# A change to a kernel

A Trainium2 kernel in raw Bass. Each change is traced through the code before it is run; then its result is given, and at the end why.

## The inputs

From the reference program:

~~~python
D_MODEL = 1024
BATCH = 1
SEQ = 256
DEPTH = 2
N_META = 16
N_HEADS = 16
N_KV_HEADS = 4
HEAD_DIM = 64
GQA_GROUP = N_HEADS // N_KV_HEADS
WINDOW = 128
BLOCK = 128
FRONT_PAD = (-N_META) % BLOCK
POOL_WINDOWS = (2, 4, 8, 16)
N_POOL_GROUPS = len(POOL_WINDOWS)
POOL_GROUP_DIM = D_MODEL // 8
POOL_DIM = N_POOL_GROUPS * POOL_GROUP_DIM
Q_DIM = N_HEADS * HEAD_DIM
KV_DIM = N_KV_HEADS * HEAD_DIM
IN_COLS = POOL_DIM + Q_DIM + 2 * KV_DIM + 2 * D_MODEL
SPLITS = [POOL_DIM, POOL_DIM + Q_DIM, POOL_DIM + Q_DIM + KV_DIM,
          POOL_DIM + Q_DIM + 2 * KV_DIM, POOL_DIM + Q_DIM + 2 * KV_DIM + D_MODEL]
D_FF = ((8 * D_MODEL // 3 + 127) // 128) * 128
RMS_EPS = 1e-6
NEG_INF = -1e30
FFN1_PRE, FFN1_POST, MIX_PRE, MIX_POST, FFN2_PRE, FFN2_POST = range(6)
kernel_name = "hybrid_pool_swa_gated_macaron"
_drawn_inputs = setup_inputs
def setup_inputs(seed: int = 0) -> dict:
    key = jax.random.key(seed)
    ks = jax.random.split(key, 13)
    nrm = lambda k, shape, fan_in: jax.random.normal(k, shape, jnp.float32) * (fan_in ** -0.5)
    x = jax.random.normal(ks[0], (BATCH, SEQ, D_MODEL), jnp.float32)
    meta_tokens = jax.random.normal(ks[1], (N_META, D_MODEL), jnp.float32)
    norm_g = 1.0 + 0.05 * jax.random.normal(ks[2], (DEPTH, 6, D_MODEL), jnp.float32)
    ffn_w_in = nrm(ks[3], (DEPTH, 2, D_MODEL, 2 * D_FF), D_MODEL)
    ffn_w_out = nrm(ks[4], (DEPTH, 2, D_FF, D_MODEL), D_FF)
    w_in = nrm(ks[5], (DEPTH, D_MODEL, IN_COLS), D_MODEL)
    pool_w_grp = nrm(ks[6], (DEPTH, N_POOL_GROUPS, POOL_GROUP_DIM, POOL_GROUP_DIM), POOL_GROUP_DIM)
    pool_scale = 1.0 + 0.05 * jax.random.normal(ks[7], (DEPTH, POOL_DIM), jnp.float32)
    w_pool_proj = nrm(ks[8], (DEPTH, POOL_DIM, D_MODEL), POOL_DIM)
    sinks = 0.5 * jax.random.normal(ks[9], (DEPTH, N_HEADS), jnp.float32)
    w_attn_proj = nrm(ks[10], (DEPTH, Q_DIM, D_MODEL), Q_DIM)
    w_o = nrm(ks[11], (DEPTH, D_MODEL, D_MODEL), D_MODEL)
    return {"x": x, "meta_tokens": meta_tokens, "norm_g": norm_g,
            "ffn_w_in": ffn_w_in, "ffn_w_out": ffn_w_out, "w_in": w_in,
            "pool_w_grp": pool_w_grp, "pool_scale": pool_scale,
            "w_pool_proj": w_pool_proj, "sinks": sinks,
            "w_attn_proj": w_attn_proj, "w_o": w_o}
def setup_inputs(seed=0):
    import zlib
    import numpy as np
    out = dict(_drawn_inputs(seed))
    spreads = {}
    factors = {'sinks': 5.523}
    for name, (base, spread) in spreads.items():
        noise = np.random.default_rng([zlib.crc32(name.encode()), seed]).standard_normal(out[name].shape)
        drawn = base * np.exp(spread * noise) if base else spread * noise
        out[name] = __import__('jax').numpy.asarray(drawn.astype(out[name].dtype))
    for name, factor in factors.items():
        out[name] = (out[name] * factor).astype(out[name].dtype)
    return out
~~~

## The kernel

This version passes the check below. Parts that the changes do not touch are left out, as marked.

~~~python
from contextlib import ExitStack
import numpy as np
import concourse.bass as bass
from concourse import mybir
F32 = mybir.dt.float32
F32R = mybir.dt.float32r
ALU = mybir.AluOpType
ACT = mybir.ActivationFunctionType
AX_X = mybir.AxisListType.X
ds = bass.ds
P = 128
D = 1024
SEQ = 256
META = 16
T = META + SEQ
DEPTH = 2
HEADS, KV_HEADS, DH = 16, 4, 64
WINDOW = 128
POOL_WINDOWS = (2, 4, 8, 16)
GROUPS = len(POOL_WINDOWS)
POOL_DIM = GROUPS * P
Q_DIM = HEADS * DH
KV_DIM = KV_HEADS * DH
# ... lines 24 to 31 left out
B1, B2 = slice(META, META + P), slice(META + P, T)
BAND = T + META + P
FAR = 1e33
PAD = POOL_WINDOWS[-1]
# ... lines 36 to 42 left out
T_KV, T_Q, T_POOL, T_GATE, T_PP, T_AP, T_WO = 52, 56, 64, 68, 84, 92, 100
TILES = 160
# ... lines 45 to 47 left out
FFN_LAG = 8
TR0 = FFN_LAG - 4
# ... lines 50 to 52 left out
def head_at(i):
    tile, side = divmod(i, 2)
    group, t = divmod(tile, 4)
    return 8 * group + 4 * side + t
def kv_at(i):
    tile, side = divmod(i, 2)
    return 2 * (tile // 4) + side
def unit_k(u):
# ... lines 61 to 63 left out
    return GROUPS if U_PP <= u < U_AP else KD
# ... lines 65 to 70 left out
def trunk(nc, x, meta_tokens, norm_g, ffn_w_in, ffn_w_out, w_in, pool_w_grp, pool_scale, w_pool_proj,
          sinks, w_attn_proj, w_o, geometry, out):
    with ExitStack() as ctx:
        def sb(name, shape, dt=F32):
            return ctx.enter_context(nc.sbuf_tensor(name, shape, dt))
        def sem(name):
            return ctx.enter_context(nc.semaphore(name))
        raw = sb("raw", [P, RING, KD * UW])
        w_hi = sb("w_hi", [P, RING, KD * UW], F32R)
        w_lo = sb("w_lo", [P, RING, KD * UW], F32R)
        h = sb("h", [P, KD, T])
        x_hi = sb("x_hi", [P, KD, T], F32R)
        x_lo = sb("x_lo", [P, KD, T], F32R)
        y = sb("y", [P, KD, T])
        sq = sb("sq", [P, 2, T])
        acc = sb("acc", [P, T])
        r = sb("r", [P, T])
        tmp = sb("tmp", [P, 2, PAD + T])
        var = sb("var", [P, 4])
        rt = sb("rt", [P, 4])
        half = sb("half", [P, 4])
        ident = sb("ident", [P, P])
        ones = sb("ones", [P, 1])
        g_all = sb("g_all", [P, DEPTH * NORMS * KD + DEPTH * GROUPS])
        g_cur = sb("g_cur", [P, NORMS * KD])
        g_next = sb("g_next", [P, KD])
# ... lines 97 to 115 stand in the diff
        arena = sb("arena", [P, arena_bytes // 4])
        base = nc.sbuf_base - arena_bytes
        def place(items):
            at, placed = base, []
            for name, shape, dt in items:
                placed.append(nc.alloc_sbuf_tensor_at(name, shape, dt, offset=at))
# ... lines 122 to 130 stand in the diff
        first_x = gates[:, 0:8, :].rearrange("p a t -> p (a t)")[:, 0:2 * D].rearrange("p (b d) -> p b d", b=2)
        first_meta = gates[0:META, 8:12, :].rearrange("p a t -> p (a t)")[:, 0:D]
        n_rows = DEPTH * NORMS * KD + DEPTH * GROUPS
        first_rows = gates[0:n_rows, 12, 0:P]
        out_sb = gates[:, 0:8, :].rearrange("p a t -> p (a t)")[:, 0:2 * D].rearrange("p (b d) -> p b d", b=2)
        bank = [ctx.enter_context(nc.psum_tensor(f"bank{b}", [P, 512], F32)) for b in range(8)]
        score_bank = (bank[2], bank[3])
        pT_bank, pTm_bank, o_bank, small = bank[4], bank[5], bank[6], bank[7]
        warm = o_bank
        S_SUM, S_BC = 0, 128
        inputs_in = sem("inputs_in")
        geo_in = sem("geo_in")
        raw_landed = [sem(f"raw_landed{s}") for s in range(RING)]
        w_grp_in = sem("w_grp_in")
        out_stored = sem("out_stored")
        consts = sem("consts")
# ... lines 147 to 150 left out
        tile_read = sem("tile_read")
        layer_consts = sem("layer_consts")
        first_T = sem("first_T")
        rows_read = sem("rows_read")
        h_ready = sem("h_ready")
        t_ready = sem("t_ready")
        xhi_ready = sem("xhi_ready")
        xlo_ready = sem("xlo_ready")
        sq_done = sem("sq_done")
        acc_done = sem("acc_done")
        ssq_done = sem("ssq_done")
        var_ready = sem("var_ready")
        rt_ready = sem("rt_ready")
        bcast_done = sem("bcast_done")
        r_ready = sem("r_ready")
        silu_done = sem("silu_done")
# ... lines 167 to 172 stand in the diff
        s0_step = sem("s0_step")
        s0_exp = sem("s0_exp")
        score_done = sem("score_done")
        biased = sem("biased")
        row_max = sem("row_max")
        neg_max = sem("neg_max")
        exp_done = sem("exp_done")
        den_ready = sem("den_ready")
        inv_ready = sem("inv_ready")
        p_ready = sem("p_ready")
        pT_done = sem("pT_done")
        pT_ready = sem("pT_ready")
        o_done = sem("o_done")
# ... lines 186 to 198 left out
        def split_parts(u, halves=False):
# ... lines 200 to 203 left out
            from_raw = raw[:, s, :].rearrange("p (k s t c) -> p t k s c", s=2, t=2, c=DH)
            to_hi, to_lo = (w[:, s, :].rearrange("p (k t s c) -> p t k s c", s=2, t=2, c=DH) for w in (w_hi, w_lo))
            return [(from_raw[:, t], to_hi[:, t], to_lo[:, t]) for t in range(2)]
        block = ctx.enter_context(nc.Block())
        WIN_STEPS = sum(g + 2 for g in range(GROUPS))
        @block.sync
        def _(sp):
# ... lines 211 to 238 left out
            with sp.Fori(0, DEPTH) as l:
# ... lines 240 to 242 left out
                v0, g0 = k0 + KV_DIM, k0 + 2 * KV_DIM
                for u in range(U_K, U_PP):
# ... lines 245 to 249 left out
                    if U_Q <= u < U_POOL:
                        c = q0 + (8 * ((u - U_Q) // 2) + 2 * ((u - U_Q) % 2)) * DH
                        to = raw[:, u % RING, :].rearrange("p (k s c) -> p k s c", s=2, c=P)
                        for side in range(2):
                            load(u, w[:, :, c + side * 4 * DH:c + side * 4 * DH + P], to[:, :, side, :])
# ... lines 255 to 263 left out
                for m in range(4):
# ... lines 265 to 267 left out
                    for g in range(2):
                        for side in range(2):
                            load(u, wa[g, side, :, :, m * UW:(m + 1) * UW], to[side * DH:(side + 1) * DH, g])
# ... lines 271 to 275 left out
            for half_d in range(2):
                for b in range(2):
# ... lines 278 to 281 left out
                    c = slice(half_d * (D // 2), (half_d + 1) * (D // 2))
# ... lines 283 to 285 left out
        def _(pe):
# ... lines 287 to 291 left out
            def products(ps, w, a_hi, a_lo, start, stop, t0):
                pe.matmul(ps[:, t0:T], w[0], a_hi[:, t0:T], start=start, stop=False)
                pe.matmul(ps[:, t0:T], w[0], a_lo[:, t0:T], start=False, stop=False)
                return pe.matmul(ps[:, t0:T], w[1], a_hi[:, t0:T], start=False, stop=stop)
            def unit_split(u, l, more=0):
                pe.wait_ge(lo_done, l * UNITS + u + RING + 1 + more)
            def tile_free(t, l, lag, more=0):
                pe.wait_ge(tile_read, l * TILES + t - lag + 1 + TR0 + more)
            def deep_pair(u, l, a_hi, a_lo, operand_ready, extra=None, t=None, t0=0):
                unit_split(u, l)
                unit_split(u + 1, l)
                for k in range(KD):
                    operand_ready(k)
                    for c in range(4):
# ... lines 306 to 309 left out
                        last = products(bank[c], weights(u + c // 2, k, c % 2), a_hi[:, k, :], a_lo[:, k, :],
                                        k == 0, k == KD - 1, t0)
                        if k == KD - 1:
                            last.then_inc(first_done if c % 2 == 0 else unit_done, 1)
            def unit_tile(u, l, mt, b, nk, a_hi, a_lo, t0=0):
                for k in range(nk):
                    last = products(bank[b], weights(u, k, mt), a_hi[:, k, :], a_lo[:, k, :], k == 0, k == nk - 1, t0)
                last.then_inc(first_done if mt == 0 else unit_done, 1)
# ... lines 318 to 322 left out
            def sum_squares(q, l):
# ... lines 324 to 326 left out
                for part in range(3):
# ... lines 328 to 331 left out
                    src = acc[:, :] if part == 0 else sq[:, part - 1, :]
                    for b in range(3):
                        m = min(P, T - b * P)
                        last = pe.matmul(small[0:m, S_SUM + b:S_SUM + b + 1], src[:, b * P:b * P + m], ones[:, 0:1],
                                         start=(part == 0 and b == 0), stop=(part == 2), skip_group_check=True)
                last.then_inc(ssq_done, 1)
            def keep_warm(n):
                for _ in range(n):
                    pe.matmul(warm[:, 0:P], ident[:, :], ident[:, :], start=True, stop=True)
            def spread_rms(q, l):
                pe.wait_ge(rt_ready, l * NORMS + q + 1)
                for b in range(3):
                    n = min(P, T - b * P)
                    last = pe.matmul(small[:, S_BC + b * P:S_BC + b * P + n], rt[0:n, b:b + 1].to_broadcast([n, P]),
                                     ident[0:n, 0:n], start=True, stop=True)
                last.then_inc(bcast_done, 1)
            def x_tile(n, l):
                pe.wait_ge(xlo_ready, l * 4 * KD + n + 1)
            def ffn(f, l, t0=0):
# ... lines 351 to 358 left out
                with pe.Fori(0, N_OUT // 4) as i:
                    for j in range(4):
                        unit_split(u0 + j, l, i * 4)
                        pe.wait_ge(hid_ready, l * 2 * KF + f * KF + OUT_K0[j] + OUT_K[j])
                        for mt in range(2):
                            if j == 0:
                                tile_free(tile0 + mt, l, 2, i * 2)
                            for k in range(OUT_K[j]):
                                kk = OUT_K0[j] + k
                                last = products(bank[mt], weights(u0 + j, k, mt), hid_hi[:, kk, :], hid_lo[:, kk, :],
                                                kk == 0, kk == KF - 1, t0)
                            if mt == 0 and j == 3:
                                last.then_inc(first_done, 1)
                        last.then_inc(unit_done, 1)
                sum_squares(4 * f + 1, l)
# ... lines 374 to 385 stand in the diff
            def scores0(l):
                for i in range(HEADS):
                    last = pe.matmul((o_bank, small)[i % 2][0:META, i // 2 * META:(i // 2 + 1) * META], qT[rows(i), i // 2, 0:META],
                                     kT[rows(i), i // 8, 0:META], start=True, stop=True)
                last.then_inc(s0_done, 1)
            def scores(i, l):
                if i >= 2:
                    pe.wait_ge(biased, l * HEADS + i - 1)
                sc = score_bank[i % 2]
                pe.matmul(sc[:, 0:T], qT[rows(i), i // 2, B2], kT[rows(i), i // 8, 0:T], start=True, stop=True)
                pe.matmul(sc[:, T:BAND], qT[rows(i), i // 2, B1], kT[rows(i), i // 8, 0:META + P], start=True,
                          stop=True).then_inc(score_done, 1)
            def turn_p(i, l):
                pe.wait_ge(p_ready, l * HEADS + i + 1)
                if i >= 1:
                    pe.wait_ge(pT_ready, l * HEADS + i)
# ... lines 402 to 410 stand in the diff
                    pe.wait_ge(v_ready, 2 * l + 2)
                    pe.wait_ge(s0_step, (l + 1) * S0_STEPS)
                if i % 2 == 0 and i >= 2:
                    pe.wait_ge(olo_ready, l * KD + i // 2)
                o = o_bank[rows(i), :]
# ... lines 416 to 427 stand in the diff
                    pe.wait_ge(w_grp_in, l * 16 + 16)
                    pe.wait_ge(r_ready, l * 3 + 2)
                else:
                    pe.wait_ge(zlo_ready, l * GROUPS + g)
                pe.matmul(small[:, S_BC:S_BC + T], w_grp[:, g, :], pool_u[:, g, PAD:], start=True, stop=True
                          ).then_inc(grp_done, 1)
            def after_kv(l, t0):
# ... lines 435 to 441 stand in the diff
                for i in range(HEADS + 3):
                    if i < HEADS:
                        u, mt = U_GATE + i // 2, i % 2
                        if mt == 0:
                            unit_split(u, l)
                        tile_free(T_GATE + i, l, 2)
                        unit_tile(u, l, mt, mt, KD, x_hi, x_lo, t0)
                        scores(i, l)
                    if 2 <= i < HEADS + 2:
                        turn_p(i - 2, l)
                    if i >= 3:
                        attend(i - 3, l)
                    if i in GROUP_STEPS:
                        group(GROUP_STEPS.index(i), l)
                    if i >= HEADS:
                        m = i - HEADS
                        if m == 0:
                            pe.wait_ge(zlo_ready, (l + 1) * GROUPS)
                            pe.wait_ge(biased, (l + 1) * HEADS)
                        unit(U_PP + m, l, T_PP + 2 * m, (2 * (m % 2), 2 * (m % 2) + 1), 2 if m == 0 else 4,
                             GROUPS, z_hi, z_lo, t0=t0)
                unit(U_PP + 3, l, T_PP + 6, (2, 3), 4, GROUPS, z_hi, z_lo, t0=t0)
                pe.wait_ge(olo_ready, (l + 1) * KD)
                for m in range(4):
                    b = 2 * (m % 2)
                    unit(U_AP + m, l, T_AP + 2 * m, (b, b + 1), 4, KD, o_hi, o_lo, t0=t0)
# ... lines 468 to 477 left out
            pe.wait_ge(consts, 1)
            pe.transpose(small[:, 0:n_rows], first_rows, ident[0:n_rows, 0:n_rows]).then_inc(first_T, 1)
            for k in range(KD):
# ... lines 481 to 483 left out
                pe.transpose(b[:, 0:META], first_meta[:, k * P:(k + 1) * P], ident[0:META, 0:META])
                pe.transpose(b[:, B1], first_x[:, 0, k * P:(k + 1) * P], ident[:, :])
                pe.transpose(b[:, B2], first_x[:, 1, k * P:(k + 1) * P], ident[:, :]).then_inc(first_T, 1)
            with pe.Fori(0, DEPTH) as l:
# ... lines 488 to 492 left out
                with pe.Else():
                    after_kv(l, META)
            for k in range(KD):
                pe.wait_ge(h_ready, KD * 3 * DEPTH + k + 1)
                if k == 0:
                    pe.wait_ge(tile_read, DEPTH * TILES + TR0)
                for b in range(2):
                    last = pe.transpose(bank[2 * b + k // 4][:, k % 4 * P:(k % 4 + 1) * P], h[:, k, (B1, B2)[b]], ident[:, :])
                    if k % 4 == 3:
                        last.then_inc(final_T, 1)
        @block.scalar
        def _(act):
            act.sem_inc(silu_done, 2)
            def split_hi(u, l, more=0):
                act.wait_ge(raw_landed[u % RING], landed_at(u, l, more))
                act.wait_ge(unit_done, l * UNITS + u + 1 + (more * 4))
                for w, hi, _ in split_parts(u):
                    last = act.activation(hi, w, ACT.Copy)
                last.then_inc(hi_done, 1)
# ... lines 512 to 518 left out
            def pre_norm(n, columns, h_before):
                for k in range(KD):
                    act.wait_ge(h_ready, h_before + k + 1)
                    act.activation(x_hi[:, k, :], h[:, k, :], ACT.Copy, scale=columns[:, k:k + 1]).then_inc(xhi_ready, 1)
                    square(n, k, h[:, k, :], h_ready, h_before + k + 1)
            def silus(f, l, pair, more=0):
                for j in range(2):
                    act.wait_ge(tile_read, l * TILES + T_FFN_IN[f] + 4 * pair + j + 1 + TR0 + more * 4)
                    act.wait_ge(hf_ready, l * 2 * KF + f * KF + 2 * pair + j + 1 + more * 2)
                    act.activation(silu[:, j, :], gate_r[:, j, :], ACT.Silu).then_inc(silu_done, 1)
            def ffn(f, l):
# ... lines 530 to 543 left out
                def out_squares(i):
                    for m in (2 * i, 2 * i + 1):
                        square(l * NORMS + 4 * f + 1, m, y[:, m, :], tile_read,
                               l * TILES + T_FFN_OUT[f] + m + 1 + TR0)
# ... lines 548 to 556 left out
                    out_squares(3)
                else:
                    with act.If(l < DEPTH - 1):
                        split_hi(0, l + 1)
                        split_hi(1, l + 1)
                        split_hi(2, l + 1)
                    out_squares(3)
            def exps(i, l):
                act.wait_ge(neg_max, l * HEADS + i + 1)
                s, st = s_buf[:, i % 3, :], stats[:, i % 3, :]
                act.activation(s[:, 0:T], s[:, 0:T], ACT.Exp, bias=st[:, 2:3], accum_out=st[:, 4:5])
                act.activation(s[:, T:BAND], s[:, T:BAND], ACT.Exp, bias=st[:, 3:4], accum_out=st[:, 5:6])
                act.activation(st[:, 6:8], st[:, 2:4], ACT.Exp, bias=sink_cur[:, i:i + 1]).then_inc(exp_done, 1)
            def take_pT(i, l):
# ... lines 571 to 578 stand in the diff
            def merge_hi(m, l):
                act.wait_ge(merged, l * KD + m + 1)
                act.activation(x_hi[:, m, :], gates[:, m, :], ACT.Copy, scale=0.5).then_inc(xhi_ready, 1)
            act.preload_act_table(ACT.Silu)
            split_hi(0, 0)
            split_hi(1, 0)
            act.dma_start(geo[:, :], geometry).then_inc(geo_in, 16)
            act.dma_start(sink_all[:, :], sinks.rearrange("(o l) h -> o (l h)", o=1).to_broadcast([P, DEPTH * HEADS])
                          ).then_inc(geo_in, 16)
            act.wait_ge(layer_consts, 1)
            pre_norm(0, g_next, 0)
            split_hi(2, 0)
            with act.Fori(0, DEPTH) as l:
                ffn(0, l)
                act.wait_ge(layer_consts, l + 2)
                pre_norm(l * NORMS + 2, g_cur[:, 2 * KD:3 * KD], l * 3 * KD + KD)
                act.preload_act_table(ACT.Exp)
                for u in range(41, 46):
                    split_hi(u, l)
# ... lines 598 to 603 stand in the diff
                for i in range(HEADS + 3):
                    if i == 0:
                        act.wait_ge(s0_step, l * S0_STEPS + S0_SHIFTED)
                        act.activation(s0[0:META, :, 0:META], s0[0:META, :, 0:META], ACT.Exp)
                        act.activation(stats0[:, 2, :], stats0[:, 1, :], ACT.Exp).then_inc(s0_exp, 1)
                    if 1 <= i <= HEADS:
                        tanh(i - 1, l)
                    if i % 2 == 0 and i < HEADS:
                        split_hi(49 + i // 2, l)
                    if i >= HEADS:
                        split_hi(57 + i - HEADS, l)
                    if 2 <= i < HEADS + 2:
                        take_pT(i - 2, l)
                    if i < HEADS:
# ... lines 618 to 629 left out
                for m in range(4):
                    square(l * NORMS + 3, m, y[:, m, :], tile_read, l * TILES + T_WO + m + 1 + TR0)
                split_hi(67, l)
                for m in range(4, 6):
                    square(l * NORMS + 3, m, y[:, m, :], tile_read, l * TILES + T_WO + m + 1 + TR0)
                split_hi(68, l)
                for m in range(6, 8):
                    square(l * NORMS + 3, m, y[:, m, :], tile_read, l * TILES + T_WO + m + 1 + TR0)
# ... lines 638 to 641 left out
            for n in range(3):
                act.wait_ge(final_T, n + 1)
                act.activation(out_sb[:, n % 2, n // 2 * (D // 2):(n // 2 + 1) * (D // 2)], bank[(0, 2, 1)[n]][:, :], ACT.Copy
                               ).then_inc(out_ready, 1)
        @block.vector
        def _(dve):
            dve.sem_inc(lo_done, RING)
            dve.sem_inc(tile_read, TR0)
            def split_lo(u, l, more=0):
                dve.wait_ge(hi_done, l * UNITS + u + 1 + more)
                for w, hi, lo in split_parts(u):
                    last = dve.tensor_tensor(lo, w, hi.bitcast(F32), ALU.subtract)
                last.then_inc(lo_done, 1)
# ... lines 655 to 665 left out
            def layer_columns(l):
# ... lines 667 to 671 left out
                dve.tensor_copy(scale_cur[:, :], g_all[:, ds(l * GROUPS + if_first, GROUPS)])
# ... lines 673 to 677 left out
            def mean_square(q, l):
                dve.wait_ge(ssq_done, l * NORMS + q + 2)
                dve.tensor_scalar(var[:, 0:2], small[:, S_SUM:S_SUM + 2], 1.0 / D, EPS, ALU.mult, ALU.add)
                n = T - 2 * P
                dve.tensor_scalar(var[0:n, 2:3], small[0:n, S_SUM + 2:S_SUM + 3], 1.0 / D, EPS, ALU.mult, ALU.add
# ... lines 683 to 687 left out
            def x_low(at, columns, k):
                dve.wait_ge(xhi_ready, at + k + 1)
                dve.scalar_tensor_tensor(out=x_lo[:, k, :], in0=h[:, k, :], scalar=columns[:, k:k + 1],
                                         in1=x_hi[:, k, :].bitcast(F32), op0=ALU.mult, op1=ALU.subtract
                                         ).then_inc(xlo_ready, 1)
            def boundary(n, l, at=None, columns=None):
                def normed(k):
                    dve.scalar_tensor_tensor(out=tmp[:, k % 2, 0:T], in0=y[:, k, :],
                                             scalar=g_cur[:, (2 * n + 1) * KD + k:(2 * n + 1) * KD + k + 1],
                                             in1=small[:, S_BC:S_BC + T], op0=ALU.mult, op1=ALU.mult
# ... lines 698 to 700 left out
                for k in range(KD):
                    dve.wait_ge(t_ready, l * 3 * KD + n * KD + k + 1)
                    dve.scalar_tensor_tensor(out=h[:, k, :], in0=tmp[:, k % 2, 0:T], scalar=1.0 if n == 1 else 0.5,
                                             in1=h[:, k, :], op0=ALU.mult, op1=ALU.add).then_inc(h_ready, 1)
# ... lines 705 to 710 left out
            def take_gate(f, l, unit, mp=0):
                for j in range(2):
                    tile_done(U_FFN_IN[f] + unit, F_FFN_IN[f] + unit, l, j, mp * 2, mp * 2)
                    dve.wait_ge(silu_done, l * 2 * KF + f * KF + unit + j + 1 + mp * 2)
                    dve.tensor_tensor(gate_r[:, j, :], bank[4 * (unit // 2 % 2) + j][:, 0:T], r[:, :], ALU.mult).then_inc(tile_read, 1)
            def take_up(f, l, unit, mp=0):
                for j in range(2):
                    tile_done(U_FFN_IN[f] + unit, F_FFN_IN[f] + unit, l, j, mp * 2, mp * 2)
                    dve.wait_ge(hf_ready, l * 2 * KF + f * KF + unit - 1 + j + 1 + mp * 2)
                    dve.tensor_tensor(up_r[:, j, :], bank[2 + j][:, 0:T], r[:, :], ALU.mult).then_inc(tile_read, 1)
            def ffn(f, l):
# ... lines 722 to 735 left out
                def take_out(i):
                    for j in range(2):
                        tile_done(u0 + 4 * i + 3, F_FFN_OUT[f] + i, l, j)
                        dve.tensor_copy(y[:, 2 * i + j, :], bank[j][:, 0:T]).then_inc(tile_read, 1)
# ... lines 740 to 748 left out
                    mean_square(1, l)
                    split_lo_between(U_Q, l, lambda: boundary(0, l, l * 4 * KD + KD, g_cur[:, 2 * KD:3 * KD]))
                else:
                    with dve.If(l < DEPTH - 1):
                        split_lo(0, l + 1)
                        split_lo(1, l + 1)
                    take_out(3)
                    mean_square(5, l)
                    with dve.If(l < DEPTH - 1):
                        split_lo_between(2, l + 1, lambda: boundary(2, l, l * 4 * KD + 4 * KD, g_next))
                    with dve.Else():
                        boundary(2, l)
            def take(u, fin, l, banks, how):
# ... lines 762 to 767 stand in the diff
            def take_pool(n, l):
                take(U_POOL + n, F_POOL + n, l, (2 - 2 * n, 3 - 2 * n), lambda j, ps: dve.tensor_tensor(
                    pool_u[:, 2 * n + j, PAD:], ps, r[:, :], ALU.mult))
            def take_gate_tile(m, l):
                tile_done(U_GATE + m // 2, F_GATE + m // 2, l, m % 2)
                dve.tensor_tensor(gates[:, m, :], bank[m % 2][:, 0:T], r[:, :], ALU.mult).then_inc(tile_read, 1)
            def step0(n, l, ins):
                ins.then_inc(s0_step, 1)
                dve.wait_ge(s0_step, l * S0_STEPS + n)
            p0 = s0[0:META, :, 0:META]
            def softmax0_shift(l):
                dve.wait_ge(s0_done, l + 1)
# ... lines 780 to 786 stand in the diff
                step0(4, l, dve.tensor_tensor(stats0[:, 1, :], sink_cur[0:META, :], stats0[:, 0, :], ALU.subtract))
                step0(5, l, dve.tensor_tensor(p0, p0, stats0[:, 0, :].unsqueeze(2).to_broadcast([META, HEADS, META]),
                                              ALU.subtract))
            def softmax0_end(l):
                dve.wait_ge(s0_exp, l + 1)
                step0(6, l, dve.reduce_sum(stats0[:, 3, :], p0, AX_X))
                step0(7, l, dve.tensor_tensor(stats0[:, 3, :], stats0[:, 3, :], stats0[:, 2, :], ALU.add))
                step0(8, l, dve.reciprocal(stats0[:, 3, :], stats0[:, 3, :]))
                step0(9, l, dve.tensor_tensor(p0, p0, stats0[:, 3, :].unsqueeze(2).to_broadcast([META, HEADS, META]),
                                              ALU.mult))
                step0(10, l, dve.transpose(p0T[:, :, :].rearrange("p h k -> p (h k)"),
                                           s0[:, :, :].rearrange("p h k -> p (h k)")))
            def bias_and_max(i, l):
                s, st = s_buf[:, i % 3, :], stats[:, i % 3, :]
                n = l * HEADS + i + 1
                dve.wait_ge(score_done, n)
                if i >= 3:
                    dve.wait_ge(pT_done, n - 3)
                dve.scalar_tensor_tensor(out=s, in0=distance, scalar=-slopes()[head_at(i)],
                                         in1=score_bank[i % 2][:, 0:BAND], op0=ALU.mult, op1=ALU.add
                                         ).then_inc(biased, 1)
                dve.wait_ge(biased, n)
                dve.reduce_max(st[:, 0:1], s[:, 0:T], AX_X)
                dve.reduce_max(st[:, 1:2], s[:, T:BAND], AX_X).then_inc(row_max, 1)
                dve.wait_ge(row_max, n)
                dve.tensor_scalar(st[:, 2:4], st[:, 0:2], sink_cur[:, i:i + 1], -1.0, ALU.max, ALU.mult
                                  ).then_inc(neg_max, 1)
            def invert_sum(i, l):
                st = stats[:, i % 3, :]
                n = l * HEADS + i + 1
                dve.wait_ge(exp_done, n)
                dve.tensor_tensor(st[:, 4:6], st[:, 4:6], st[:, 6:8], ALU.add).then_inc(den_ready, 1)
                dve.wait_ge(den_ready, n)
                dve.reciprocal(st[:, 0:2], st[:, 4:6]).then_inc(inv_ready, 1)
            def take_o(c, l):
                dve.wait_ge(o_done, l * HEADS + 2 * c + 2)
                dve.tensor_copy(o_hi[:, c, :], o_bank[:, 0:T]).then_inc(ohi_ready, 1)
                dve.wait_ge(ohi_ready, l * KD + c + 1)
                dve.tensor_tensor(o_lo[:, c, :], o_bank[:, 0:T], o_hi[:, c, :].bitcast(F32), ALU.subtract
                                  ).then_inc(olo_ready, 1)
            def mix(g, l):
                dve.wait_ge(win_done, l * GROUPS + g + 1)
                dve.scalar_tensor_tensor(out=pool_u[:, g, PAD:], in0=win[:, g % 2, PAD:],
                                         scalar=1.0 / POOL_WINDOWS[g], in1=pool_u[:, g, PAD:],
                                         op0=ALU.mult, op1=ALU.subtract).then_inc(mixed_ready, 1)
            def take_z(g, l):
                dve.wait_ge(grp_done, l * GROUPS + g + 1)
                ps = small[:, S_BC:S_BC + T]
                dve.tensor_scalar(z_hi[:, g, :], ps, scale_cur[:, g:g + 1], None, ALU.mult).then_inc(zhi_ready, 1)
                dve.wait_ge(zhi_ready, l * GROUPS + g + 1)
                dve.scalar_tensor_tensor(out=z_lo[:, g, :], in0=ps, scalar=scale_cur[:, g:g + 1],
                                         in1=z_hi[:, g, :].bitcast(F32), op0=ALU.mult, op1=ALU.subtract
                                         ).then_inc(zlo_ready, 1)
            def gated(first_gate, n, u, fin, l):
                b = 2 * (n % 2)
                dve.wait_ge(tanh_done, l * 2 * KD + first_gate + 2 * n + 2)
                def how(j, ps):
                    g = gates[:, first_gate + 2 * n + j, :]
                    return dve.scalar_tensor_tensor(out=g, in0=g, scalar=1.0, in1=ps, op0=ALU.add, op1=ALU.mult)
                take(u, fin, l, (b, b + 1), how)
            def merge_lo(m, l):
                dve.wait_ge(xhi_ready, l * 4 * KD + 2 * KD + m + 1)
                dve.scalar_tensor_tensor(out=x_lo[:, m, :], in0=gates[:, m, :], scalar=0.5,
                                         in1=x_hi[:, m, :].bitcast(F32), op0=ALU.mult, op1=ALU.subtract
# ... lines 851 to 854 left out
                dve.wait_ge(first_T, k + 2)
                dve.tensor_copy(h[:, k, :], bank[k % 4][:, 0:T]).then_inc(h_ready, 1)
            dve.wait_ge(rows_read, 1)
            dve.tensor_copy(g_next[:, :], g_all[:, 0:KD]).then_inc(layer_consts, 1)
            dve.wait_ge(layer_consts, 1)
            split_lo(0, 0)
            split_lo(1, 0)
            for k in range(KD):
                x_low(0, g_next, k)
            split_lo(2, 0)
            with dve.Fori(0, DEPTH) as l:
                layer_columns(l)
                ffn(0, l)
                split_lo_between(41, l, lambda: mean_square(2, l))
# ... lines 869 to 874 stand in the diff
                    take_q(n, l)
                    split_lo(44 + n, l)
                take_pool(0, l)
                softmax0_shift(l)
                split_lo(48, l)
                take_pool(1, l)
                for i in range(HEADS + 4):
                    if i >= 5 and i % 2 == 1:
                        take_o((i - 5) // 2, l)
                    if 1 <= i <= HEADS:
                        take_gate_tile(i - 1, l)
                        invert_sum(i - 1, l)
                    if i - 1 in GROUP_STEPS:
                        take_z(GROUP_STEPS.index(i - 1), l)
# ... lines 889 to 913 left out
                def take_y(n):
                    b = 2 * (n % 2)
                    take(U_WO + n, F_WO + n, l, (b, b + 1), lambda j, ps: dve.tensor_copy(y[:, 2 * n + j, :], ps))
# ... lines 917 to 928 left out
        def _(pool):
            pool.sem_inc(hf_ready, 2)
            pool.memset(ident[:, :], 0.0).then_inc(win_step, 1)
# ... lines 932 to 935 left out
            pool.affine_select(out=ident[:, :], in_=ident[:, :], compare_op=ALU.not_equal, fill=1.0, base=0,
                               pattern=[[-1, P]], channel_multiplier=1).then_inc(consts, 1)
            def add_squares(q, l):
                for m in range(1, KD - 2):
                    pool.wait_ge(sq_done, (l * NORMS + q) * KD + m + 1)
                    if m == 1:
                        pool.wait_ge(ssq_done, l * NORMS + q + 1)
                        pool.tensor_tensor(acc[:, :], sq[:, 0, :], sq[:, 1, :], ALU.add).then_inc(acc_done, 1)
                    else:
                        pool.wait_ge(acc_done, (l * NORMS + q) * (KD - 3) + m - 1)
                        pool.tensor_tensor(acc[:, :], acc[:, :], sq[:, m % 2, :], ALU.add).then_inc(acc_done, 1)
# ... lines 947 to 949 left out
            def ffn(f, l):
                add_squares(4 * f, l)
                inverse_rms(4 * f, l)
                with pool.Fori(0, KF // 2) as i:
                    for j in range(2):
                        n = l * 2 * KF + f * KF + i * 2 + j
                        pool.wait_ge(silu_done, n + 3)
                        pool.wait_ge(tile_read, l * TILES + T_FFN_IN[f] + i * 4 + 3 + j + TR0)
                        pool.tensor_tensor(hid_hi[:, ds(i * 2 + j, 1), :].rearrange("p o t -> p (o t)"), silu[:, j, :],
                                           up_r[:, j, :], ALU.mult).then_inc(hid_hi_ready, 1)
                        pool.tensor_tensor(hid_f[:, j, :], silu[:, j, :], up_r[:, j, :], ALU.mult).then_inc(hf_ready, 1)
# ... lines 961 to 967 left out
            def window(g, l):
                done = sum(n + 2 for n in range(g))
                src, at = pool_u[:, g, :], 0
                for d in range(g + 1):
                    lag = 1 << d
                    dst = win[:, (2 * g - d) % 2, :]
                    a = at + lag
                    pool.tensor_tensor(dst[:, a:], src[:, a:], src[:, a - lag:PAD + T - lag], ALU.add
                                       ).then_inc(win_step, 1)
                    src, at = dst, a
                    pool.wait_ge(win_step, l * WIN_STEPS + done + d + 2)
                pool.tensor_tensor(src[:, PAD:2 * PAD], src[:, PAD:2 * PAD], ramp[:, g, :], ALU.mult
                                   ).then_inc(win_step, 1)
                pool.wait_ge(win_step, l * WIN_STEPS + done + g + 3)
                pool.sem_inc(win_done, 1)
# ... lines 983 to 996 stand in the diff
                    if i in WINDOW_STEPS:
                        g = WINDOW_STEPS.index(i)
                        pool.wait_ge(tile_read, l * TILES + T_POOL + g + 1 + TR0)
                        if g >= 1:
                            pool.wait_ge(mixed_ready, l * GROUPS + g)
                        window(g, l)
                    if i >= 1:
                        normalise(i - 1, l)
                for m in range(KD):
                    pool.wait_ge(tile_read, l * TILES + T_AP + m + 1 + TR0)
                    pool.tensor_tensor(gates[:, m, :], gates[:, m, :], gates[:, KD + m, :], ALU.add
                                       ).then_inc(merged, 1)
                add_squares(3, l)
                inverse_rms(3, l)
                ffn(1, l)
Q_BANKS = ((4, 5), (0, 1), (2, 3), (0, 1))
WARM_RMS, WARM_X = 8, 10
WINDOW_STEPS = (0, 2, 4, 6)
MIX_STEPS = (1, 3, 5, 7)
GROUP_STEPS = (3, 5, 7, 9)
S0_STEPS, S0_SHIFTED = 10, 5
def geometry_table():
    keys = np.arange(T)
    parts = []
    for first, n_keys in ((META + P, T), (META, META + P)):
        d = (first + np.arange(P))[:, None] - keys[None, :n_keys]
# ... lines 1023 to 1029 stand in the diff
_INS = ["x", "meta_tokens", "norm_g", "ffn_w_in", "ffn_w_out", "w_in", "pool_w_grp", "pool_scale",
        "w_pool_proj", "sinks", "w_attn_proj", "w_o"]
def kernel(**inputs):
    import concourse.bacc as bacc
    from concourse.bass_utils import run_bass_kernel_spmd
    nc = bacc.Bacc("TRN2", target_bir_lowering=False, num_devices=1)
    arrays, args = {}, []
    for name in _INS + ["geometry"]:
        a = geometry_table() if name == "geometry" else np.ascontiguousarray(inputs[name])
        arrays[f"in_{name}"] = a
        args.append(nc.dram_tensor(f"in_{name}", a.shape, F32, kind="ExternalInput").ap())
    args.append(nc.dram_tensor("out_h", (1, SEQ, D), F32, kind="ExternalOutput").ap())
    trunk(nc, *args)
    result = run_bass_kernel_spmd(nc, [arrays], core_ids=[0])
    return result.results[0]["out_h"]
~~~

## The check

Each version is built for the chip and then run in the instruction-level simulator with its race detector on. The run must end, and the outputs must be finite and agree with the reference within bounds. A version can fail by a data race, a semaphore race, a deadlock, NaN or inf, wrong values, a read of memory that it has not written, or a refusal by the build. The simulator fills memory that was never written with NaN and refuses most reads of bytes that still belong to an earlier tile.

## Change 1, to the kernel above

~~~diff
--- before.py
+++ after.py
@@ -97,19 +97,20 @@
         scale_cur = sb("scale_cur", [P, GROUPS])
         sink_all = sb("sink_all", [P, DEPTH * HEADS])
         sink_cur = sb("sink_cur", [P, HEADS])
-        geo = sb("geo", [P, BAND + HEADS * META + GROUPS * PAD])
+        geo = sb("geo", [P, BAND + META + GROUPS * PAD])
         distance = geo[:, 0:BAND]
-        causal0 = geo[0:META, BAND:BAND + HEADS * META].rearrange("p (h k) -> p h k", h=HEADS)
-        ramp = geo[:, BAND + HEADS * META:].rearrange("p (g t) -> p g t", g=GROUPS)
+        causal0 = geo[0:META, BAND:BAND + META]
+        ramp = geo[:, BAND + META:].rearrange("p (g t) -> p g t", g=GROUPS)
         def shared_sizes(items):
             return sum(-(-int(np.prod(s[1:])) * 4 // 32) * 32 for _, s, _ in items)
         ffn_items = [("hid_hi", [P, KF, T], F32R), ("hid_lo", [P, KF, T], F32R), ("gate_r", [P, 2, T], F32),
                      ("silu", [P, 2, T], F32), ("up_r", [P, 2, T], F32), ("hid_f", [P, 2, T], F32)]
         mix_items = [("kT", [P, 2, T], F32), ("v_tok", [P, 2, KV_DIM], F32), ("v_meta", [META, KV_DIM], F32),
+                     ("v_pair", [4 * META, 2, P], F32),
                      ("gates", [P, 2 * KD, T], F32), ("pool_u", [P, GROUPS, PAD + T], F32),
                      ("z_hi", [P, GROUPS, T], F32R),
                      ("z_lo", [P, GROUPS, T], F32R), ("o_hi", [P, KD, T], F32R), ("o_lo", [P, KD, T], F32R),
-                     ("s", [P, 3, BAND], F32), ("pT", [P, 2, 3 * P], F32), ("pT_meta", [META, 2, 2 * P], F32),
+                     ("s", [P, 3, BAND], F32), ("pT", [P, 2, 3 * P], F32), ("pT_meta", [4 * META, 2, 2 * P], F32),
                      ("s0", [32, HEADS, 32], F32), ("stats0", [META, 4, HEADS], F32),
                      ("stats", [P, 3, 8], F32), ("w_grp", [P, GROUPS, P], F32)]
         arena_bytes = max(shared_sizes(ffn_items), shared_sizes(mix_items))
@@ -122,9 +123,11 @@
                 at += shared_sizes([(name, shape, dt)])
             return placed
         hid_hi, hid_lo, gate_r, silu, up_r, hid_f = place(ffn_items)
-        (kT, v_tok, v_meta, gates, pool_u, z_hi, z_lo, o_hi, o_lo, s_buf, pT, pT_meta, s0, stats0,
+        (kT, v_tok, v_meta, v_pair, gates, pool_u, z_hi, z_lo, o_hi, o_lo, s_buf, pT, pT_meta, s0, stats0,
          stats, w_grp) = place(mix_items)
         win = tmp
+        vT_pair = tmp[:, :, 0:P]
+        p_meta = acc
         p0T = sq[0:32].rearrange("p a t -> p (a t)")[:, 0:HEADS * 32].rearrange("p (h k) -> p h k", h=HEADS)
         qT = y
         vT = gates[:, 2 * KD - 2:2 * KD, :]
@@ -167,6 +170,7 @@
         hf_ready = sem("hf_ready")
         hid_hi_ready = sem("hid_hi_ready")
         hid_ready = sem("hid_ready")
+        v_spread = sem("v_spread")
         v_turned = sem("v_turned")
         v_ready = sem("v_ready")
         s0_done = sem("s0_done")
@@ -374,12 +378,15 @@
                 keep_warm(WARM_RMS)
                 spread_rms(4 * f + 1, l)
                 keep_warm(WARM_X)
-            def turn_v():
+            def turn_v(l):
                 for j in range(2):
                     for b, blk in enumerate((B1, B2)):
                         pe.transpose(pT_bank[:, b * KV_DIM + j * P:b * KV_DIM + (j + 1) * P], vT[:, j, blk], ident[:, :])
                 for j in range(2):
-                    last = pe.transpose(pTm_bank[:, j * P:(j + 1) * P], vT[:, j, 0:P], ident[:, :])
+                    pe.transpose(pTm_bank[:, j * P:(j + 1) * P], vT[:, j, 0:P], ident[:, :])
+                pe.wait_ge(v_spread, l + 1)
+                for j in range(2):
+                    last = pe.transpose(pTm_bank[:, KV_DIM + j * P:KV_DIM + (j + 1) * P], vT_pair[:, j, :], ident[:, :])
                 last.then_inc(v_turned, 1)
             def rows(i):
                 return slice((i % 2) * DH, (i % 2) * DH + DH)
@@ -402,9 +409,11 @@
                 s = s_buf[:, i % 3, :]
                 pe.transpose(pT_bank[:, 0:P], s[:, T + META:BAND], ident[:, :])
                 pe.transpose(pT_bank[:, P:2 * P], s[:, META:META + P], ident[:, :])
-                pe.transpose(pT_bank[:, 2 * P:3 * P], s[:, META + P:T], ident[:, :])
-                pe.transpose(pTm_bank[:, 0:P], s[:, T:T + P], ident[:, :])
-                pe.transpose(pTm_bank[:, P:2 * P], s[:, 0:P], ident[:, :]).then_inc(pT_done, 1)
+                last = pe.transpose(pT_bank[:, 2 * P:3 * P], s[:, META + P:T], ident[:, :])
+                if i % 2 == 1:
+                    c = i // 2 % 2 * 4 * META
+                    last = pe.transpose(pTm_bank[:, 0:P], p_meta[:, c:c + P], ident[:, :])
+                last.then_inc(pT_done, 1)
             def attend(i, l):
                 pe.wait_ge(pT_ready, l * HEADS + i + 1)
                 if i == 0:
@@ -416,12 +425,14 @@
                 c = slice(kv_at(i) * DH, (kv_at(i) + 1) * DH)
                 pe.matmul(o[:, 0:META], v_meta[0:META, c], p0T[0:META, i, 0:META], start=True, stop=False,
                           skip_group_check=True)
-                pe.matmul(o[:, META:T], v_meta[0:META, c], pT_meta[0:META, i % 2, :], start=False, stop=False,
-                          skip_group_check=True)
                 pe.matmul(o[:, META:T], v_tok[:, 0, c], pT[:, i % 2, 0:2 * P], start=False, stop=False,
                           skip_group_check=True)
-                pe.matmul(o[:, META + P:T], v_tok[:, 1, c], pT[:, i % 2, 2 * P:3 * P], start=False, stop=True,
-                          skip_group_check=True).then_inc(o_done, 1)
+                last = pe.matmul(o[:, META + P:T], v_tok[:, 1, c], pT[:, i % 2, 2 * P:3 * P], start=False,
+                                 stop=i % 2 == 0, skip_group_check=True)
+                if i % 2 == 1:
+                    last = pe.matmul(o_bank[:, META:T], v_pair[:, i // 8, :], pT_meta[:, i // 2 % 2, :], start=False,
+                                     stop=True, skip_group_check=True)
+                last.then_inc(o_done, 1)
             def group(g, l):
                 pe.wait_ge(mixed_ready, l * GROUPS + g + 1)
                 if g == 0:
@@ -435,7 +446,7 @@
                 for n in range(4):
                     unit(U_Q + n, l, T_Q + 2 * n, Q_BANKS[n], (8, 6, 4, 4)[n], KD, x_hi, x_lo, t0=t0)
                     if n == 2:
-                        turn_v()
+                        turn_v(l)
                 unit(U_POOL, l, T_POOL, (2, 3), 2, KD, x_hi, x_lo)
                 scores0(l)
                 unit(U_POOL + 1, l, T_POOL + 2, (0, 1), 4, KD, x_hi, x_lo)
@@ -571,8 +582,14 @@
                 act.wait_ge(pT_done, l * HEADS + i + 1)
                 if i >= 2:
                     act.wait_ge(o_done, l * HEADS + i - 1)
-                act.activation(pT[:, i % 2, :], pT_bank[:, 0:3 * P], ACT.Copy)
-                act.activation(pT_meta[0:META, i % 2, :], pTm_bank[0:META, 0:2 * P], ACT.Copy).then_inc(pT_ready, 1)
+                last = act.activation(pT[:, i % 2, :], pT_bank[:, 0:3 * P], ACT.Copy)
+                if i % 2 == 1:
+                    if i == 1:
+                        act.wait_ge(consts, l + 2)
+                    for b in range(2):
+                        rows, cols = slice(2 * META * b, 2 * META * (b + 1)), slice(P * b, P * (b + 1))
+                        last = act.activation(pT_meta[rows, i // 2 % 2, cols], pTm_bank[rows, 0:P], ACT.Copy)
+                last.then_inc(pT_ready, 1)
             def tanh(m, l):
                 act.wait_ge(tile_read, l * TILES + T_GATE + m + 1 + TR0)
                 act.activation(gates[:, m, :], gates[:, m, :], ACT.Tanh, scale=0.5).then_inc(tanh_done, 1)
@@ -598,6 +615,8 @@
                 act.wait_ge(v_turned, l + 1)
                 act.activation(v_tok[:, :, :], pT_bank[:, :].rearrange("p (b c) -> p b c", b=2), ACT.Copy
                                ).then_inc(v_ready, 1)
+                act.activation(v_pair[:, :, :], pTm_bank[0:4 * META, KV_DIM:2 * KV_DIM].rearrange("p (j c) -> p j c", j=2),
+                               ACT.Copy)
                 act.activation(v_meta[:, :], pTm_bank[0:META, 0:KV_DIM], ACT.Copy).then_inc(v_ready, 1)
                 for u in range(46, 49):
                     split_hi(u, l)
@@ -762,6 +781,15 @@
                 for j in range(2):
                     tile_done(u, fin, l, j)
                     how(j, bank[banks[j]][:, 0:T]).then_inc(tile_read, 1)
+            def spread_v(l):
+                dve.wait_ge(tile_read, l * TILES + T_KV + 4 + TR0)
+                dve.wait_ge(consts, l + 2)
+                for side in range(2):
+                    rows = slice(side * DH, (side + 1) * DH)
+                    for b in range(2):
+                        c = (2 * b + side) * META
+                        last = dve.tensor_copy(vT_pair[rows, :, c:c + META], vT[rows, :, 0:META])
+                last.then_inc(v_spread, 1)
             def take_q(n, l):
                 take(U_Q + n, F_Q + n, l, Q_BANKS[n], lambda j, ps: dve.scalar_tensor_tensor(
                     out=qT[:, 2 * n + j, :], in0=ps, scalar=DH ** -0.5, in1=r[:, :], op0=ALU.mult, op1=ALU.mult))
@@ -780,7 +808,8 @@
                 dve.wait_ge(consts, l + 2)
                 for side in range(2):
                     ps = (o_bank, small)[side][0:META, 0:HEADS // 2 * META].rearrange("p (c k) -> p c k", k=META)
-                    last = dve.tensor_tensor(s0[0:META, side::2, 0:META], ps, causal0[:, side::2, :], ALU.add)
+                    last = dve.tensor_tensor(s0[0:META, side::2, 0:META], ps,
+                                             causal0.unsqueeze(1).to_broadcast([META, HEADS // 2, META]), ALU.add)
                 step0(1, l, last)
                 step0(2, l, dve.reduce_max(stats0[:, 0, :], p0, AX_X))
                 step0(3, l, dve.tensor_tensor(stats0[:, 0, :], stats0[:, 0, :], sink_cur[0:META, :], ALU.max))
@@ -869,6 +898,7 @@
                 take_rms(2, l)
                 take(U_K, F_KV, l, (0, 1), lambda j, ps: dve.tensor_tensor(kT[:, j, :], ps, r[:, :], ALU.mult))
                 take(U_V, F_KV + 1, l, (2, 3), lambda j, ps: dve.tensor_tensor(vT[:, j, :], ps, r[:, :], ALU.mult))
+                spread_v(l)
                 split_lo(42, l)
                 split_lo(43, l)
                 for n in range(4):
@@ -983,14 +1013,19 @@
             def normalise(i, l):
                 s, st = s_buf[:, i % 3, :], stats[:, i % 3, :]
                 pool.wait_ge(inv_ready, l * HEADS + i + 1)
-                pool.tensor_tensor(s[:, 0:T], s[:, 0:T], st[:, 0:1].to_broadcast([P, T]), ALU.mult)
-                pool.tensor_tensor(s[:, T:BAND], s[:, T:BAND], st[:, 1:2].to_broadcast([P, BAND - T]), ALU.mult
-                                   ).then_inc(p_ready, 1)
+                for b, keys in ((1, s[:, 0:T]), (0, s[:, T:BAND])):
+                    inv = st[:, 1 - b:2 - b]
+                    n, c = keys.shape[1] - META, (4 * (i // 2 % 2) + 2 * b + i % 2) * META
+                    pool.tensor_tensor(p_meta[:, c:c + META], keys[:, 0:META], inv.to_broadcast([P, META]), ALU.mult)
+                    last = pool.tensor_tensor(keys[:, META:], keys[:, META:], inv.to_broadcast([P, n]), ALU.mult)
+                last.then_inc(p_ready, 1)
             with pool.Fori(0, DEPTH) as l:
                 ffn(0, l)
                 add_squares(2, l)
                 inverse_rms(2, l)
                 pool.memset(pool_u[:, :, 0:PAD], 0.0)
+                pool.memset(vT_pair, 0.0)
+                pool.memset(pT_meta[:, :, :], 0.0)
                 pool.memset(s0[:, :, :], 0.0).then_inc(consts, 1)
                 pool.wait_ge(consts, l + 2)
                 for i in range(HEADS + 1):
@@ -1023,7 +1058,7 @@
         parts.append(np.where(keys[None, :n_keys] < META, 0.0, np.where((d >= 0) & (d < WINDOW), d, FAR)))
     k = np.arange(META)
     mask = np.where(k[None, :] <= (np.arange(P)[:, None] % META), 0.0, -1e30)
-    parts.append(np.tile(mask, (1, HEADS)))
+    parts.append(mask)
     t = np.arange(PAD) + 1
     parts.append(np.tile(np.concatenate([w / np.minimum(t, w) for w in POOL_WINDOWS])[None], (P, 1)))
     return np.concatenate(parts, axis=1).astype(np.float32)
~~~

### Trace

1. Hunks in order.
- `geo` shrinks to `BAND + META + GROUPS * PAD` columns, and `causal0` becomes [16, 16].
- `v_pair` [64, 2, 128] is new and `pT_meta` grows to [64, 2, 256].
- `vT_pair` is a view of `tmp` and `p_meta` is `acc` under a new name.
- The semaphore `v_spread` is new.
- `turn_v(l)` adds two transposes into `pTm_bank` columns 256:512.
- `turn_p` transposes `p_meta[:, c:c + P]` once per odd head.
- `attend` does one meta matmul per pair over all 128 partitions of `o_bank`.
- `take_pT` copies two blocks of `pTm_bank` on odd heads; ACT also fills `v_pair`.
- DVE gains `spread_v`; `softmax0_shift` broadcasts the mask.
- `normalise` becomes four Pool instructions, with meta columns going to `p_meta`. Pool gains two memsets.
- `geometry_table` appends the mask once.

2. Geometry. The mask is [128, 16], so the table has BAND + 16 + 64 columns, as `geo` has, and the DRAM tensor takes `a.shape`. `causal0.unsqueeze(1)` broadcast to [16, 8, 16] gives every head the same mask that the tile gave. Consistent.

3. `tmp` as `vT_pair`. Could the Pool memset hit `tmp` while DVE's boundary still reads it? The memset follows `inverse_rms(2, l)`. That depends on the sum of squares of all eight h blocks, which depends on `h_ready`, incremented by the very instructions that read `tmp`. Ordered. `spread_v` waits `consts` at l+2, which is set after the memsets (the increment is on the last Pool memset). PE waits `v_spread` at l+1. Later writes to `win` wait for `tile_read` of the pool tiles. Those tiles come from matmuls issued after `turn_v` on PE, and matmuls complete in program order. Closed.

4. Layout of the values. `vT_pair` column (2b+side)·16+k holds V channels only on partitions of that side, and the rest is 0. After the transpose, `v_pair` row (2b+side)·16+k has nonzero columns only in that side's 64. `p_meta` for head i, block b, sits at (4·(i//2%2)+2b+i%2)·16. `pT_meta` rows 32b to 32b+31 are filled only in columns 128b to 128b+127, and the others stay 0 from the memset. So the contraction over 64 rows gives each side and block its own 16 keys. `b = 1` takes `s[:, 0:T]` with `st[:, 0:1]`, which is the B2 block, as in `scores`. `i // 8` is the group, matching `kv_at`. Values agree.

5. Accumulation in `o_bank`. For an even head, `start=True` on columns 0:16 of partitions 0:64 clears the bits of quadrants 0 and 1. The odd head does the same in quadrants 2 and 3. The Trainium skill's PSUM page says the clear covers the bank on the written quadrants only. The pair matmul then adds to columns 16:272 on all four quadrants, whose bits the `v_tok` matmuls set. `take_o` waits for both heads. The sum holds.

6. `pT_meta` and `v_pair`. ACT waits `consts` at i = 1 before its first write, so the zeroing precedes it. Slot `i // 2 % 2` is rewritten two pairs later: at i = 5 ACT waits `o_done` ≥ 4, while the slot's last reader was head 1. Start partitions 0 and 32 are ordinary. `v_pair` is written before the second `v_ready` increment on the same ACT queue, a strict FIFO, and PE waits 2l+2. Nothing found. `pTm_bank`: `turn_p(3)` waits `pT_ready` ≥ 3, past ACT's read at head 1.

7. `p_meta`: initial contents. All of `acc` was written by `add_squares`, so columns 128:192 read at c = 64 are finite, and output rows 64 and up are never copied. PE's earlier read of `acc` in `sum_squares(2)` precedes `ssq_done`, then the rms chain, then Pool. No NaN.

8. `p_meta`: concurrent use. Pair 0 (heads 0, 1) lives in columns 0:64 and pair 1 (heads 2, 3) in 64:128. But `turn_p(1)` has c = 0 and reads `p_meta[:, 0:128]`, covering pair 1's columns too. `normalise(2)` writes columns (4+2+0)·16 = 96:112 and (4+0+0)·16 = 64:80. Are these two ordered?

9. From Pool to PE: `turn_p(1)` waits `p_ready` ≥ 2 and `pT_ready` ≥ 1. Head 2's normalisation raises `p_ready` to 3, which is not awaited. Earlier in the same PE trip i = 3, `tile_free(T_GATE + 3, l, 2)` needs gate tiles 0 and 1 read, and `scores(3)` needs `biased` ≥ 2. None involves `normalise(2)`.

10. From PE to Pool: `normalise(2)` waits only `inv_ready` ≥ 3, at Pool trip 3. That comes from `invert_sum(2)` in DVE trip 3, after `exp_done` ≥ 3. `exps(2)` needs `neg_max` 3, from `bias_and_max(2)`, which has no `pT_done` wait since i < 3. The body under `if i < HEADS:` on ACT is left out; with `exps(2)` in trip 2 it follows `take_pT(0)`, which waits `pT_done` ≥ 1 only. `take_gate_tile(2)` needs PE trip 2. Even if `bias_and_max(3)` came first, it waits `pT_done` ≥ 1. Pool's `window(1)` at trip 2 waits `mixed_ready` 1, which depends on DVE's mix, not on `turn_p`. `turn_p(1)` is in PE trip 3 and would show as `pT_done` ≥ 2; nothing before `normalise(2)` requires that.

11. So Pool's write of columns 64:80 and 96:112 and PE's read of 0:128 are unordered. The values read there reach only output rows 64:128 of `pTm_bank`, which nobody copies, so the result would stay right, but the overlap of bytes is real.

12. Other trips. `normalise(3)` follows `exps(3)`, hence `take_pT(1)`, so it is ordered. `turn_p(3)` reads 64:192 while `normalise(4)` writes 0:16 and 32:48: disjoint. `normalise(6)` against `turn_p(5)`: in DVE trip 7, `take_o(1)` waits `o_done` ≥ 4, from `attend(3)` in PE trip 6, one trip before `turn_p(5)`. Unordered again, and likewise for heads 10 and 14.

13. Weighing. The layout, the zeroing and the accumulation hold, and no cycle of waits appears. The one fault is the 128-column read of a 64-column slot in `p_meta`, which overlaps the next pair's slot for c = 0. It does not alter numbers, but the race detector should meet it at heads 1 and 2 of the first layer. The forecast is a data race.

Verdict before the run: it fails with a data race (chance of passing: 8 in 100).

### Result

The version failed with a data race.

~~~text
RaceCondition: Single-core race (core 0)
WRITE(acc) without proper synchronization with prior op READ(acc) which is PE instruction #2182, but this WRITE is only synchronized with PE instructions through #2152.
Prior Instruction I-2000 :  PE Matmult out=[dt.float32@bank5_set:[[512, 128], [1, 128]]] in=[dt.float32@ident_set:[[128, 128], [1, 128]], dt.float32@acc_set:[[272, 128], [1, 128]]] start_tensor_calc=True stop_tensor_calc=True is_transpose=True tile_size=(128, 128) tile_position=(0, 0)  update:S[pT_done]++1
Current Instruction I-9817 :  PL TensorTensor wait:S[inv_ready]>=R[Pool_tmp_9814] out=[dt.float32@acc_set+96:[[272, 128], [1, 16]]] in=[dt.float32@s_65_set+832:[[1248, 128], [1, 16]], dt.float32@stats_70_set+16:[[24, 128], [0, 16]]] op=AluOpType.mult 
~~~

## Trying a fix

Steps 8 to 11 found this fault. The READ(acc) is `turn_p(1)` at `c = 0`; its `[1, 128]` columns take in `acc_set+96`, where `normalise(2)` writes block `b = 1`. The read can shrink to the pair's own `4 * META` columns, which costs no wait.

~~~diff
--- before.py
+++ after.py
@@ -413,5 +413,5 @@
                 if i % 2 == 1:
                     c = i // 2 % 2 * 4 * META
-                    last = pe.transpose(pTm_bank[:, 0:P], p_meta[:, c:c + P], ident[:, :])
+                    last = pe.transpose(pTm_bank[0:4 * META, 0:P], p_meta[:, c:c + 4 * META], ident[:, :])
                 last.then_inc(pT_done, 1)
             def attend(i, l):
~~~

Neighbouring pairs now use disjoint columns, 0:64 and 64:128. A slot's next writer is ordered: `bias_and_max(4)` waits `pT_done` for two heads before `normalise(4)` can run, and later pairs repeat this. The transpose writes `pTm_bank` rows 0:64, exactly those `take_pT` copies. The remaining risk is a fault this race hid, in the pair matmul over four quadrants or in the aliasing of `tmp`; both hold when recounted, so passing is likely. Chance of passing: 88 in 100.

The patched version passed the check.

The pass confirms that reading `4 * META` columns removes the race and leaves the outputs within bounds; the patched version was not run on a chip. The patch cures the overlap at every pair, adds no wait and gives up nothing of the change. A `pT_done` wait in `normalise` would also order the bytes, but would forbid an overlap that disjoint slots allow. The slot and column in the message fit head 14 after head 13 as well as head 2 after head 1.

## Why change 1 failed

The rule comes from the message: a write must be ordered after an earlier read of the same bytes, whether or not the values read are used.

Before the change, the meta columns stayed in `s_buf[:, i % 3, :]`. The 128-column transposes read inside their own head's slot, and that slot's next writer, `bias_and_max(i + 3)`, waits for that head's `pT_done`. The new `p_meta` slots are 64 columns wide, so the same read width no longer stays inside one slot.

On a chip the code makes this harmless: columns 64:128 reach only rows 64:128 of `pTm_bank`, and `take_pT` copies rows 0:64. Only the checker objects (chip not run).

The trace in hindsight. Steps 8 to 11 decided it: a 128-column read over 64-column slots, with `normalise(2)` waiting only for `inv_ready` ≥ 3.

Steps 10 and 12 rest partly on left-out lines, the ACT body under `if i < HEADS:`; step 10 says so, step 12 uses the same placement without repeating it. The later pairs in step 12 (heads 6, 10, 14) were not shown separately, since the checker stopped at one race. The patched version's pass supports, for the simulator, what steps 2 to 7 concluded about layout, aliasing, zeroing and accumulation.

To carry over. When a scratch buffer is split into slots, compare the width of each read with the slot stride, not only with the columns whose values are used. If a read spills into the next slot, look for a wait that orders it before that slot's next writer, even when the spilled values are discarded.
